# Finer start-up of the second weight unit with filler matmuls, and re-timed spare weight slots and scalar-engine work at the entry to the feed-forward blocks

A Trainium2 kernel in raw Bass, reviewed for correctness before it was run.

## The reference

~~~python
import jax, jax.numpy as jnp
from jax import lax
import numpy as np
D_MODEL = 2048
BATCH = 1
SEQ = 256
DEPTH = 1
HEAD_DIM = 128
N_HEADS_FOX = 8
N_HEADS_DIL = 8
DIL_PATTERNS = ((128, 1), (512, 4), (2048, 16))
Q_BLOCK = 128
D_FF = 5632
CONV_WIDTH = 3
EPS = 1e-6
NEG_INF = -1e30
W_FOX = N_HEADS_FOX * HEAD_DIM
W_DIL = N_HEADS_DIL * HEAD_DIM
IN_SPLITS = (W_FOX, W_FOX, W_FOX, N_HEADS_FOX, W_DIL, W_DIL, W_DIL, D_MODEL, D_MODEL)
IN_COLS = sum(IN_SPLITS)
kernel_name = "hybrid_fox_dilated_convffn"
def rms_norm(x, g):
    xf = x.astype(jnp.float32)
    y = xf * lax.rsqrt(jnp.mean(xf * xf, axis=-1, keepdims=True) + EPS)
    return (y * g.astype(jnp.float32)).astype(x.dtype)
def alibi_slopes(n_heads):
    return jnp.asarray(2.0 ** (-8.0 * np.arange(1, n_heads + 1) / n_heads), dtype=jnp.float32)
def split_heads(a, n_heads):
    b, s, _ = a.shape
    return a.reshape(b, s, n_heads, HEAD_DIM).transpose(0, 2, 1, 3)
def merge_heads(a):
    b, h, s, d = a.shape
    return a.transpose(0, 2, 1, 3).reshape(b, s, h * d)
def fox_attention(q, k, v, log_f):
    b, h, s, d = q.shape
    nb = s // Q_BLOCK
    scale = 1.0 / np.sqrt(d)
    c = jnp.cumsum(log_f, axis=-1)
    qb = q.reshape(b, h, nb, Q_BLOCK, d).transpose(2, 0, 1, 3, 4)
    cb = c.reshape(b, h, nb, Q_BLOCK).transpose(2, 0, 1, 3)
    kpos = jnp.arange(s)
    def block(args):
        n, qn, cn = args
        sc = jnp.einsum('bhqd,bhkd->bhqk', qn, k) * scale
        sc = sc + cn[..., :, None] - c[:, :, None, :]
        qpos = n * Q_BLOCK + jnp.arange(Q_BLOCK)
        sc = jnp.where(kpos[None, :] <= qpos[:, None], sc, NEG_INF)
        p = jax.nn.softmax(sc, axis=-1)
        return jnp.einsum('bhqk,bhkd->bhqd', p, v)
    o = lax.map(block, (jnp.arange(nb), qb, cb))
    return o.transpose(1, 2, 0, 3, 4).reshape(b, h, s, d)
def dilated_pattern(q, k, v, slopes, window, dil):
    b, h, s, d = q.shape
    steps = window // dil
    L = s // dil
    nb = -(-L // steps)
    Lp = nb * steps
    scale = 1.0 / np.sqrt(d)
    def to_sub(a):
        return a.reshape(b, h, L, dil, d).transpose(0, 1, 3, 2, 4)
    qs = jnp.pad(to_sub(q), ((0, 0), (0, 0), (0, 0), (0, Lp - L), (0, 0)))
    qb = qs.reshape(b, h, dil, nb, steps, d)
    def band(a):
        ap = jnp.pad(to_sub(a), ((0, 0), (0, 0), (0, 0), (steps, Lp - L), (0, 0)))
        prev = ap[:, :, :, :Lp].reshape(b, h, dil, nb, steps, d)
        cur = ap[:, :, :, steps:].reshape(b, h, dil, nb, steps, d)
        return jnp.concatenate([prev, cur], axis=4)
    kb, vb = band(k), band(v)
    sc = jnp.einsum('bhrnqd,bhrnkd->bhrnqk', qb, kb) * scale
    i = jnp.arange(steps)[:, None]
    j = jnp.arange(2 * steps)[None, :]
    dist = i + steps - j
    ksub = jnp.arange(nb)[:, None, None] * steps + j[None] - steps
    valid = (dist >= 0) & (dist <= steps) & (ksub >= 0)
    penalty = slopes[None, :, None, None, None, None] * (dil * dist).astype(jnp.float32)
    sc = jnp.where(valid, sc - penalty, NEG_INF)
    m = jnp.max(sc, axis=-1, keepdims=True)
    e = jnp.exp(sc - m)
    den = jnp.sum(e, axis=-1)
    o = jnp.einsum('bhrnqk,bhrnkd->bhrnqd', e, vb) / den[..., None]
    lse = m[..., 0] + jnp.log(den)
    def from_sub(a, tail):
        a = a.reshape((b, h, dil, Lp) + tail)[:, :, :, :L]
        perm = (0, 1, 3, 2) + tuple(range(4, 4 + len(tail)))
        return a.transpose(perm).reshape((b, h, s) + tail)
    return from_sub(o, (d,)), from_sub(lse, ())
def dilated_attention(q, k, v, slopes):
    outs, lses = [], []
    for window, dil in DIL_PATTERNS:
        o, l = dilated_pattern(q, k, v, slopes, window, dil)
        outs.append(o)
        lses.append(l)
    o = jnp.stack(outs, axis=0)
    w = jax.nn.softmax(jnp.stack(lses, axis=0), axis=0)
    return jnp.sum(w[..., None] * o, axis=0)
def qk_norm(a, g):
    af = a.astype(jnp.float32)
    af = af * lax.rsqrt(jnp.mean(af * af, axis=-1, keepdims=True) + EPS)
    return af * g.astype(jnp.float32)[None, :, None, :]
def setup_inputs(seed: int = 0) -> dict:
    key = jax.random.key(seed)
    ks = jax.random.split(key, 20)
    f32 = jnp.float32
    def nrm(k, shape, scale):
        return jax.random.normal(k, shape, f32) * scale
    return {
        "x": jax.random.normal(ks[0], (BATCH, SEQ, D_MODEL), f32),
        "g_attn": 1.0 + nrm(ks[1], (DEPTH, D_MODEL), 0.02),
        "w_in": nrm(ks[2], (DEPTH, D_MODEL, IN_COLS), D_MODEL ** -0.5),
        "b_forget": 3.0 + nrm(ks[3], (DEPTH, N_HEADS_FOX), 0.5),
        "g_q_fox": 1.0 + nrm(ks[4], (DEPTH, N_HEADS_FOX, HEAD_DIM), 0.02),
        "g_k_fox": 1.0 + nrm(ks[5], (DEPTH, N_HEADS_FOX, HEAD_DIM), 0.02),
        "g_q_dil": 1.0 + nrm(ks[6], (DEPTH, N_HEADS_DIL, HEAD_DIM), 0.02),
        "g_k_dil": 1.0 + nrm(ks[7], (DEPTH, N_HEADS_DIL, HEAD_DIM), 0.02),
        "w_br_fox": nrm(ks[8], (DEPTH, W_FOX, D_MODEL), W_FOX ** -0.5),
        "w_br_dil": nrm(ks[9], (DEPTH, W_DIL, D_MODEL), W_DIL ** -0.5),
        "w_out": nrm(ks[10], (DEPTH, D_MODEL, D_MODEL), D_MODEL ** -0.5),
        "g_ffn": 1.0 + nrm(ks[11], (DEPTH, D_MODEL), 0.02),
        "w_up": nrm(ks[12], (DEPTH, D_MODEL, 2 * D_FF), D_MODEL ** -0.5),
        "w_conv": nrm(ks[13], (DEPTH, CONV_WIDTH, 2 * D_FF), CONV_WIDTH ** -0.5),
        "b_conv": nrm(ks[14], (DEPTH, 2 * D_FF), 0.02),
        "w_down": nrm(ks[15], (DEPTH, D_FF, D_MODEL), D_FF ** -0.5),
    }
def reference(x, g_attn, w_in, b_forget, g_q_fox, g_k_fox, g_q_dil, g_k_dil,
              w_br_fox, w_br_dil, w_out, g_ffn, w_up, w_conv, b_conv, w_down):
    b, s, _ = x.shape
    offs = np.cumsum(IN_SPLITS)[:-1].tolist()
    slopes = alibi_slopes(N_HEADS_DIL)
    for l in range(DEPTH):
        h = rms_norm(x, g_attn[l])
        proj = h @ w_in[l]
        qa, ka, va, fa, qb, kb, vb, ga, gb = jnp.split(proj, offs, axis=-1)
        q_a = qk_norm(split_heads(qa, N_HEADS_FOX), g_q_fox[l])
        k_a = qk_norm(split_heads(ka, N_HEADS_FOX), g_k_fox[l])
        v_a = split_heads(va, N_HEADS_FOX).astype(jnp.float32)
        log_f = jax.nn.log_sigmoid((fa + b_forget[l]).astype(jnp.float32)).transpose(0, 2, 1)
        o_a = merge_heads(fox_attention(q_a, k_a, v_a, log_f)).astype(x.dtype)
        q_b = qk_norm(split_heads(qb, N_HEADS_DIL), g_q_dil[l])
        k_b = qk_norm(split_heads(kb, N_HEADS_DIL), g_k_dil[l])
        v_b = split_heads(vb, N_HEADS_DIL).astype(jnp.float32)
        o_b = merge_heads(dilated_attention(q_b, k_b, v_b, slopes)).astype(x.dtype)
        merged = jax.nn.sigmoid(ga) * (o_a @ w_br_fox[l]) + jax.nn.sigmoid(gb) * (o_b @ w_br_dil[l])
        x = x + merged @ w_out[l]
        h = rms_norm(x, g_ffn[l])
        u = h @ w_up[l]
        up = jnp.pad(u, ((0, 0), (CONV_WIDTH - 1, 0), (0, 0)))
        wc = w_conv[l]
        conv = sum(wc[t] * up[:, t:t + s] for t in range(CONV_WIDTH)) + b_conv[l]
        gate, val = jnp.split(conv, 2, axis=-1)
        x = x + (jax.nn.silu(gate) * val) @ w_down[l]
    return x
_drawn_inputs = setup_inputs
def setup_inputs(seed=0):
    import zlib
    import numpy as np
    out = dict(_drawn_inputs(seed))
    spreads = {}
    factors = {'g_attn': 6.108,
     'g_q_fox': 8.0,
     'g_k_fox': 8.0,
     'g_q_dil': 8.0,
     'g_k_dil': 8.0,
     'g_ffn': 3.962,
     'b_conv': 3.969}
    for name, (base, spread) in spreads.items():
        noise = np.random.default_rng([zlib.crc32(name.encode()), seed]).standard_normal(out[name].shape)
        drawn = base * np.exp(spread * noise) if base else spread * noise
        out[name] = __import__('jax').numpy.asarray(drawn.astype(out[name].dtype))
    for name, factor in factors.items():
        out[name] = (out[name] * factor).astype(out[name].dtype)
    return out
~~~

## The kernel before

This version passed the check below.

Parts that the change does not touch are left out, as marked.

~~~python
import numpy as np
from contextlib import ExitStack
import concourse.bass as bass
from concourse import mybir
P = 128
SEQ = 256
RT = SEQ // P
DM = 2048
HD = 128
NHEADS = 16
D_FF = 5632
NB = 512
KU = 2
UNIT = KU * NB
UPR = 8
KT = DM // P
RAW_SLOTS = 4
EPS = 1e-6
NEG = -1e30
GROUPS = 4
X_SLOTS = (3, 5)
WARM_UP = 9
FF0 = 31
BLOCKS = D_FF // NB
CT = NB // P
RING = 6
FF_UNIT = UPR * (FF0 - 1)
QU = 2
HK = KU * QU
GATE_UNIT = 96
PLAIN = UPR - 2 * QU
LATE = 4
STEPS = ("P3", "P1", "P7", "P6", "P5", "P2", "P4")
QX = QU + 1
FULL = 2
# ... lines 36 to 54 left out
GATES = gate_units()
GATE_LOADS = [unit for unit in GATES if unit[0] == "G"]
GATE_LOAD_AT = {unit: k for k, unit in enumerate(GATE_LOADS)}
BR_UNIT = GATE_UNIT + len(GATES)
OUT_UNIT = BR_UNIT + 4 * UPR
GATE_PARTS = ("P3", "P5", "P6")
# ... lines 61 to 72 left out
OUT_BANKS = ((6, 7), (1, 3), (0, 2))
# ... lines 74 to 102 left out
        units += some("P2", 0, 1) + some("P4", 0, 1) + some("P2", 2) + some("P4", 2)
        units += plain(0, 0) + down(2) + plain(0, 1) + down(3)
    units += [("D", BLOCKS - 2, u) for u in range(LATE - 1, UPR)]
    units += [("D", BLOCKS - 1, u) for u in range(UPR)]
    return units
FFN = ffn_units()
AT = {unit: FF_UNIT + m for m, unit in enumerate(FFN)}
UNITS = FF_UNIT + len(FFN)
LOADS = [unit for unit in FFN if unit[0] != "S"]
LOAD_AT = {unit: m for m, unit in enumerate(LOADS)}
WIDE_AT = 18
FIRST_SLOTS = (8, 9, 0, 1, 2, 3)
MORE_SLOTS = (5, 6)
NARROW_AT = WIDE_AT + 8
SLOTS = 10
SHIFTED = (12, 13, 14, 15)
def slot_of(k):
    if k < WIDE_AT:
        return FIRST_SLOTS[k % 6]
    m = (k - WIDE_AT) % 8
    return (MORE_SLOTS + FIRST_SLOTS)[m] if k < NARROW_AT or m != 1 else 4
def next_in_slot(k):
    return next((m for m in range(k + 1, len(LOADS)) if slot_of(m) == slot_of(k)), len(LOADS))
def load_count(k):
    before = raw_use(FF_UNIT - 1)[1] if slot_of(k) < RAW_SLOTS else 0
    return before + sum(slot_of(m) == slot_of(k) for m in range(k + 1))
def sums_before(i):
    return QU * 4 + sum(quarters(b) for b in range(i))
X_PLAIN = WIDE_AT + MORE_SLOTS.index(6)
PART_AT = {name: n + 1 for n, name in enumerate(STEPS)}
FA_COL = 3 * 1024
DIL_COL = FA_COL + 8
GATE_COL = DIL_COL + 3 * 1024
assert FF_UNIT == OUT_UNIT + 3 * UPR
S_ID = 0
S_GATT = S_ID + P
S_GFFN = S_GATT + KT
S_GQK = S_GFFN + KT
S_MHALF = S_GQK + 32
S_SEL = S_MHALF + 8
S_WC = S_SEL + 8
S_BC = S_WC + 3 * 88
S_BF = S_BC + 88
S_SLOPE = S_BF + 8
S_N = S_SLOPE + 8
WF_PAD = P - 16
C_U = 0
C_M = C_U + P
C_MASK = C_M + P
C_ND = C_MASK + 3 * P
C_CNT = C_ND + 3 * P
C_N = C_CNT + 3 * P
def decoder_layer(nc, x, x_t, smalls, consts, w_in, w_fox, w_dil, w_out, w_up, w_down, decay_dram, out):
    f32 = mybir.dt.float32
    f32r = mybir.dt.float32r
    ALU = mybir.AluOpType
    ACT = mybir.ActivationFunctionType
    AX = mybir.AxisListType
# ... lines 161 to 167 left out
    with ctx:
        def sb(name, shape, dt=f32):
            return ctx.enter_context(nc.sbuf_tensor(name, shape, dt))
        def sem(name):
            return ctx.enter_context(nc.semaphore(name))
# ... lines 173 to 192 left out
        acc = ctx.enter_context(nc.psum_tensor("acc", [P, 8, 512], f32))
# ... lines 194 to 269 left out
        xrs2 = st[:, 88:90]
        nrs2 = st[:, 92:94]
        mx, nmx, den, rden = st[:, 24:26], st[:, 26:28], st[:, 28:30], st[:, 30:32]
        xss, xms, xrs = st[:, 32:34], st[:, 34:36], st[:, 36:38]
        ssp = st[:, 40:48]
        fz, fb, fn = (forget[:, i, :] for i in range(3))
        slope = st[:, 64:65]
        lf_keep = st[:, 48:64]
        x_in = [sem(f"x_in{r}") for r in range(RT)]
        xt_in = [sem(f"xt_in{u}") for u in range(UPR)]
        smalls_in, consts_in, wf_in, x_again, out_done = (
            sem("smalls_in"), sem("consts_in"), sem("wf_in"), sem("x_again"), sem("out_done"))
        first_tile, gains_in, tile_high, tile_split, warm_data = (
            sem("first_tile"), sem("gains_in"), sem("tile_high"), sem("tile_split"), sem("warm_data"))
        w_loaded = [sem(f"w_loaded{s}") for s in range(SLOTS)]
        x_loaded = [sem(f"x_loaded{q}") for q in range(QX)]
        y_loaded = [sem(f"y_loaded{q}") for q in range(QX)]
        x_summed = [sem(f"x_summed{q}") for q in range(QX)]
        y_summed = [sem(f"y_summed{q}") for q in range(QX)]
        hi_done, lo_done, used = sem("hi_done"), sem("lo_done"), sem("unit_used")
        sums_x, ms_x, rs_x, rs_x8 = sem("sums_x"), sem("ms_x"), sem("rs_x"), sem("rs_x8")
        h_hi, h_lo, ident_in, pad_done, rs_scaled = (
            sem("h_hi"), sem("h_lo"), sem("ident_in"), sem("pad_done"), sem("rs_scaled"))
        sq_ready, ms_ready, rs_ready, qn_done = sem("sq_ready"), sem("ms_ready"), sem("rs_ready"), sem("qn_done")
        qkt_ready, qkt_done, act_evac = sem("qkt_ready"), sem("qkt_done"), sem("act_evac")
# ... lines 295 to 334 left out
        def _(sp):
            def load(R, u, src):
                n = UPR * R + u
                if n == RAW_SLOTS:
                    sp.wait_ge(tile_split, KU)
                elif n > RAW_SLOTS:
                    sp.wait_ge(lo_done, n - RAW_SLOTS)
                s = u % RAW_SLOTS
                sp.dma_start(raw[:, s, :].rearrange("p (k n) -> p k n", k=KU), src).then_inc(w_loaded[s], 16)
            def round_of(R, w, col):
                for u in range(UPR):
                    load(R, u, w[:, KU * u:KU * u + KU, col:col + NB])
            def load_late(n, src):
                if n >= BR_UNIT + RAW_SLOTS:
                    sp.wait_ge(lo_done, n - RAW_SLOTS)
                s = raw_use(n)[0]
                sp.dma_start(raw[:, s, :].rearrange("p (k n) -> p k n", k=KU), src).then_inc(w_loaded[s], 16)
            def br_tile(m):
                c, u = m // 4 % 4, m % 4
# ... lines 354 to 357 left out
            def load_gate(k):
                _, c, side, j = GATE_LOADS[k]
                to = raw[:, k % RAW_SLOTS, :].rearrange("p (k n) -> p k n", k=KU)
                sp.dma_start(to, gate_tile(side, c, 2 * QU + j)).then_inc(w_loaded[k % RAW_SLOTS], 16)
            def load_gate_b11(c, q):
                to = raw_x[:, q, :].rearrange("p (k n) -> p k n", k=KU)
# ... lines 364 to 376 left out
            def load_b22(i, q):
                sp.dma_start(y_at[q], up_tile(1, i, second_pair(q))).then_inc(y_loaded[q], 16)
            def load_unit(unit):
                s = slot_of(LOAD_AT[unit])
                to = raw_at[s]
# ... lines 382 to 384 left out
                    src = w_down[unit[1], unit[2], :, :]
                else:
                    _, c, u = unit
                    src = w_out_v[:, KU * u:KU * u + KU, NB * c:NB * c + NB]
                    to = to.rearrange("p (k n) -> p k n", k=KU)
                sp.dma_start(to, src).then_inc(w_loaded[s], 16)
            for u in range(UPR):
                k = slice(KU * u, KU * u + KU)
                if u == 0:
                    sp.dma_start(raw[:, 0, 0:NB], w_in_v[:, 0, 0:NB]).then_inc(first_tile, 16)
                    sp.dma_start(xt[:, k, :], x_t[:, k, :]).then_inc(xt_in[0], 16)
                    sp.dma_start(raw[:, 0, NB:2 * NB], w_in_v[:, 1, 0:NB]).then_inc(w_loaded[0], 16)
                else:
                    sp.dma_start(xt[:, k, :], x_t[:, k, :]).then_inc(xt_in[u], 16)
                    load(0, u, w_in_v[:, k, 0:NB])
            sp.dma_start(xr[:, 0, :], x_rows[:, 0, :]).then_inc(x_in[0], 16)
            for u in range(UPR):
                load(1, u, w_in_v[:, KU * u:KU * u + KU, 1024:1024 + NB])
                if u == 1:
                    sp.dma_start(xr[:, 1, :], x_rows[:, 1, :]).then_inc(x_in[1], 16)
            sp.dma_start(smalls_sb[:, S_WC:S_N], smalls[:, S_WC:S_N]).then_inc(smalls_in, 16)
            for g in range(GROUPS):
                base = (0 if g < 2 else DIL_COL) + (g % 2) * NB
                for m in range(3):
                    if 3 * g + m > 1:
# ... lines 410 to 415 left out
            for k in range(RAW_SLOTS):
                sp.wait_ge(lo_done, GATE_UNIT - RAW_SLOTS + k)
                load_gate(k)
            for n, unit in enumerate(GATES, GATE_UNIT):
                if unit[0] == "G":
                    k = GATE_LOAD_AT[unit] + RAW_SLOTS
                    sp.wait_ge(lo_done, n)
                    if k < len(GATE_LOADS):
                        load_gate(k)
# ... lines 425 to 429 left out
                if name == "P5":
                    sp.wait_ge(lo_done, n)
                    load_gate_b21(c, q)
                elif name == "P2" and c < 3:
                    sp.wait_ge(t4_added, QU * c + q + 1)
                    load_gate_b11(c + 1, q)
                elif name == "P4" and c < 3:
                    sp.wait_ge(lo_done, n)
                    load_gate_b22(c + 1, q)
            for m in range(RAW_SLOTS, 4 * UPR):
# ... lines 440 to 445 left out
                load_b22(0, q)
            for q in range(QU):
                load_b11(0, q)
            sp.wait_ge(o_lo, NHEADS)
            for k in range(2):
                load_unit(LOADS[k])
            for k in range(RAW_SLOTS):
                sp.wait_ge(lo_done, FF_UNIT - RAW_SLOTS + k)
                load_unit(LOADS[2 + k])
            for n, unit in enumerate(FFN, FF_UNIT):
                if unit[0] != "S":
                    k = next_in_slot(LOAD_AT[unit])
                    if unit == ("U", 0, 1, 1):
                        sp.wait_ge(part_lo, PART_AT["P5"])
                        sp.wait_ge(plain_lo, 2)
                        for m in range(WIDE_AT, WIDE_AT + len(MORE_SLOTS)):
                            load_unit(LOADS[m])
                    if k < len(LOADS) and LOAD_AT[unit] not in SHIFTED:
                        sp.wait_ge(lo_done, n)
                        load_unit(LOADS[k])
                    continue
                _, i, name, q = unit
                if unit == ("S", 1, "P6", 0):
                    sp.wait_ge(lo_done, n)
                    for k in SHIFTED:
                        load_unit(LOADS[next_in_slot(k)])
                elif unit == ("S", 1, "P2", 0):
                    sp.wait_ge(more_lo, len(STEPS))
                    load_unit(LOADS[NARROW_AT + 1])
                if name == "P5":
                    sp.wait_ge(lo_done, n)
                    load_b21(i, q)
                elif name == "P2" and i + 1 < BLOCKS:
                    if i >= FULL and q == 0:
                        sp.wait_ge(t4_added, QU * 4 + i - FULL + 1)
                    else:
                        sp.wait_ge(lo_done, n)
                    load_b11(i + 1, q)
                    if i == FULL - 1 and q == QU - 1:
                        sp.wait_ge(lo_done, AT[LOADS[X_PLAIN]])
                        load_b11(FULL, QU)
                elif name == "P4" and i + 1 < BLOCKS:
                    sp.wait_ge(lo_done, n)
                    load_b22(i + 1, q)
                    if i == FULL - 1 and q == QU - 1:
                        sp.wait_ge(more_lo, len(STEPS))
                        load_b22(FULL, QU)
            for c in range(4):
                for r in range(RT):
                    sp.wait_ge(d_added, 8 * (BLOCKS - 1) + 2 * c + r + 1)
                    sp.dma_start(out_rows[:, r, c * NB:(c + 1) * NB], xr[:, r, c * NB:(c + 1) * NB])\
                        .then_inc(out_done, 16)
            sp.wait_ge(out_done, 16 * 4 * RT)
        @block.tensor
        def _(pe):
            def rows_unit(n, act, kts, banks, first, last, row0=None):
                pe.wait_ge(lo_done, n)
                s = n % RING
                for r in range(RT):
# ... lines 505 to 512 left out
                    if row0 is not None and r == 0:
                        mm.then_inc(row0, 1)
                mm.then_inc(used, 1)
            def plain_unit(n, act, kts, o0, o1, u0_wait):
                pe.wait_ge(lo_done, n)
                s = n % RING
                for r, o in enumerate((o0, o1)):
                    if r == 1 and u0_wait:
                        pe.wait_ge(u0_copied, u0_wait)
                    for k, kt in enumerate(kts):
# ... lines 523 to 528 left out
                        mm = nc.tensor.matmul(o, lhsT=a_l, rhs=w_hi[:, s, k, :], start=False,
                                              stop=kt == KT - 1, skip_group_check=True)
                mm.then_inc(used, 1)
            def product_unit(n, name, q, o, first, last):
                pe.wait_ge(lo_done, n)
                s = n % RING
                for k in range(KU):
# ... lines 536 to 541 left out
                    mm = nc.tensor.matmul(o, lhsT=a_l, rhs=w_hi[:, s, k, :], start=False, stop=last and k == KU - 1,
                                          skip_group_check=True)
                mm.then_inc(used, 1)
            def transpose_block(src, banks, ready):
                for b in range(2):
                    for j in range(2):
# ... lines 548 to 571 left out
            def attend_values(h, v0, v1):
# ... lines 573 to 576 left out
                nc.tensor.matmul(bank[6][:, P:SEQ], lhsT=v1, rhs=prob_t[:, 2 * P:3 * P],
                                 start=False, stop=True).then_inc(o_ready, 1)
            def first_unit(banks):
                for kt in range(KU):
                    pe.wait_ge(tile_split, kt + 1)
                    pe.wait_ge(h_lo, kt + 1)
                    for r in range(RT):
                        a_h = actA[:, kt, r * P:(r + 1) * P]
                        a_l = actA[:, kt, SEQ + r * P:SEQ + (r + 1) * P]
                        nc.tensor.matmul(banks[r][:, :], lhsT=a_h, rhs=w_hi[:, 0, kt, :], start=kt == 0, stop=False)
                        nc.tensor.matmul(banks[r][:, :], lhsT=a_h, rhs=w_lo[:, 0, kt, :], start=False, stop=False)
                        mm = nc.tensor.matmul(banks[r][:, :], lhsT=a_l, rhs=w_hi[:, 0, kt, :], start=False, stop=False)
                mm.then_inc(used, 1)
            pe.wait_ge(warm_data, 1)
            for _ in range(WARM_UP):
                nc.tensor.matmul(bank[7][:, :], lhsT=actB[:, KT - 1, 0:P], rhs=actB[:, KT - 1, :], start=True, stop=True)
            for g in range(GROUPS):
                turned = turned_at(g)
                for m in range(3):
                    R = 3 * g + m
                    banks = bank[2 * (R % 2):2 * (R % 2) + 2]
                    if R >= 2:
                        before = R - 2
                        if before % 3 == 2:
                            pe.wait_ge(act_evac, before // 3 + 1)
                        else:
                            pe.wait_ge(qn_done, 2 * (before // 3) + before % 3 + 1)
                    for u in range(UPR):
                        if R == 0 and u == 0:
                            first_unit(banks)
                        else:
                            if R == 0:
                                pe.wait_ge(h_lo, KU * u + 2)
                            rows_unit(UPR * R + u, actA, (KU * u, KU * u + 1), banks, u == 0, u == UPR - 1)
                        slot = UPR * m + u
                        j, at = slot // 6, slot % 6
                        h = 4 * (g - 1) + j
                        if g > 0 and at == 1:
                            if j == 0:
                                pe.wait_ge(qkt_done, 4 * g)
                                pe.wait_ge(act_evac, g)
                            attend_scores(q_of(g - 1)[:, j, :], lambda a, b: k_of(g - 1)[:, j, a:b])
                        elif g > 0 and at == turn_slot(g):
# ... lines 620 to 625 left out
                        if g == 0 and slot == 15:
                            pe.wait_ge(wf_split, 2)
                            pe.wait_ge(pad_done, 1)
                            for kt in range(KT):
                                mm = nc.tensor.matmul(bank[6][:, :], lhsT=wf[:, 16 * kt:16 * kt + P],
                                                      rhs=actA[:, kt, :], start=kt == 0, stop=kt == KT - 1)
                            mm.then_inc(fa_ready, 1)
                        if g == 0 and slot == 20:
                            pe.wait_ge(lf_ready, 1)
# ... lines 635 to 637 left out
                            nc.tensor.matmul(bank[5][0:8, P:SEQ], lhsT=lf_keep[:, 8:16], rhs=upper, start=False,
                                             stop=True).then_inc(decay_summed, 1)
                        if g == 0 and slot == 17:
                            pe.wait_ge(fa_out, 1)
                            for r in range(RT):
                                for n in range(2):
                                    col = SEQ * n + r * P
                                    mm = nc.tensor.matmul(bank[5][:, 8 * r:8 * r + 8], lhsT=fa_t[:, col:col + P],
                                                          rhs=smalls_sb[0:16, S_SEL:S_SEL + 8],
                                                          start=n == 0, stop=n == 1)
                            mm.then_inc(fa_rows, 1)
            pe.wait_ge(qn_done, 2 * GROUPS)
            def gate_product(n, c, name, q):
# ... lines 651 to 668 left out
                o = bank[{"P3": second_bank, "P1": 0, "P7": 7, "P6": 0, "P5": 0, "P2": first_bank, "P4": 3}[name]]
                pe.wait_ge(lo_done, n)
                s = n % RING
                for k in range(KU):
# ... lines 673 to 874 left out
        def _(act):
# ... lines 876 to 939 left out
            def out_high(h):
# ... lines 941 to 943 left out
                else:
                    nc.scalar.activation(actB[:, h, 0:SEQ], bank[6][:, 0:SEQ], ACT.Copy).then_inc(o_hi, 1)
            def merged_high(c):
                for b in range(2):
                    act.wait_ge(mt_ready, 2 * c + b + 1)
                    kt = 4 * c + 2 * b
                    nc.scalar.activation(actA[:, kt:kt + 2, 0:SEQ],
                                         bank[4 + b][:, :].rearrange("p (j s) -> p j s", j=2),
                                         ACT.Copy).then_inc(mt_hi, 1)
            def x2_squares(c):
                act.wait_ge(x2_done, c + 1)
                if c:
                    act.wait_ge(x2_sq, RT * c)
                for r in range(RT):
                    nc.scalar.activation(gate[r], xr[:, r, c * NB:(c + 1) * NB], ACT.Square,
                                         accum_out=ssp[:, 4 * r + c:4 * r + c + 1]).then_inc(x2_sq, 1)
            def x2t_copy(c, banks):
                for b in range(2):
                    act.wait_ge(x2t_ready, 2 * c + b + 1)
# ... lines 963 to 991 left out
            act.dma_start(smalls_sb[:, S_GATT:S_GFFN], smalls[:, S_GATT:S_GFFN]).then_inc(gains_in, 16)
            act.wait_ge(warm, 1)
            nc.scalar.activation(st[:, 90:91], st[:, 91:92], ACT.Square).then_inc(warm, 1)
            for u in range(UPR):
                if u > 0:
                    act.wait_ge(xt_in[u], 16)
                for kt in (KU * u, KU * u + 1):
                    if u == 0:
                        act.wait_ge((first_tile, w_loaded[0])[kt], 16)
                        nc.scalar.activation(w_hi[:, 0, kt, :], raw[:, 0, kt * NB:(kt + 1) * NB], ACT.Copy)\
                            .then_inc(tile_high, 1)
                        if kt == 0:
                            act.wait_ge(gains_in, 16)
                            act.wait_ge(xt_in[0], 16)
                    nc.scalar.activation(actA[:, kt, 0:SEQ], xt[:, kt, :], ACT.Copy,
                                         scale=smalls_sb[:, S_GATT + kt:S_GATT + kt + 1]).then_inc(h_hi, 1)
                if 0 < u < RING:
                    high(u)
                if u == 3:
                    act.dma_start(smalls_sb[:, 0:S_GATT], smalls[:, 0:S_GATT]).then_inc(ident_in, 16)
                    act.dma_start(smalls_sb[:, S_GFFN:S_WC], smalls[:, S_GFFN:S_WC]).then_inc(ident_in, 16)
            act.wait_ge(ident_in, 32)
            for g in range(GROUPS):
                turned = turned_at(g) if g else {11: (0, 0), 12: (0, 1), 20: (1, 0), 22: (1, 1)}
                for m in range(3):
                    R = 3 * g + m
                    pair = 2 * (R % 2)
                    for u in range(UPR):
                        high(UPR * R + u + RING)
# ... lines 1021 to 1061 left out
                        elif g == 3 and slot == 19:
                            act.wait_ge(h_made, 6)
                            act.wait_ge(used, UPR * 11 + 2)
                            nc.scalar.activation(gate_quarter(0, 1, 0), h_of[1], ACT.Copy).then_inc(h_part_hi, 1)
                        elif g == 3 and slot == 20:
                            for half in range(2):
# ... lines 1068 to 1185 left out
            def scaled(part, r):
                act.wait_ge(rs_x, 2)
                nc.scalar.activation(part, part, ACT.Copy, scale=xrs2[:, r:r + 1]).then_inc(up_scaled, 1)
            def gate_silu(i):
                act.wait_ge(conv_done, 2 * i + 1)
                if i:
                    act.wait_ge(a_lo, i)
                nc.scalar.activation(silu, conv, ACT.Silu).then_inc(silu_done, 1)
            def hidden_high(i):
                act.wait_ge(a_ready, i + 1)
# ... lines 1196 to 1199 left out
                else:
                    act.wait_ge(used, AT["O", 3, UPR - 1] + 1)
                nc.scalar.activation(hidden_of(i)[:, :, 0:SEQ], silu, ACT.Copy).then_inc(a_hi, 1)
            def running_sum(n, unit):
                i = unit[1]
# ... lines 1205 to 1215 left out
                elif unit == ("S", i, "P5", quarters(i) - 1):
# ... lines 1217 to 1219 left out
                    else:
                        act.wait_ge(part_lo, len(STEPS) - 1)
                        act.wait_ge(x2_sq, RT * 4)
                    nc.scalar.activation(gate[0], bank[0][:, :], ACT.Copy, scale=xrs2[:, 0:1] if i else 1.0)\
                        .then_inc(u0_copied, 1)
                elif unit == ("U", i, 1, plain_units(i) - 1):
                    act.wait_ge(used, n + 1)
                    if i == 0:
                        act.wait_ge(rs_x, 2)
                    nc.scalar.activation(gate[1], bank[0][:, :], ACT.Copy, scale=xrs2[:, 1:2]).then_inc(u1_copied, 1)
            for n, unit in enumerate(FFN, FF_UNIT):
                running_sum(n, unit)
                if unit == ("S", 0, "P5", QU - 1):
                    x2t_copy(3, bank[4:6])
                    plain_high(3)
                elif unit == ("S", 1, "P1", QU - 1):
                    newest_tap(0, 1)
                high(n + RING)
                if unit[0] == "D":
                    if unit == ("D", BLOCKS - 2, LATE - 1):
                        newest_tap(BLOCKS - 1, 1)
                    elif unit == ("D", BLOCKS - 2, LATE):
                        hidden_high(BLOCKS - 1)
                    elif unit[2] == 6 and unit[1] < BLOCKS - 2:
                        hidden_high(unit[1] + 1)
                    elif unit[2] == 2 and FULL <= unit[1] + 1 < BLOCKS:
                        gate_silu(unit[1] + 1)
                    continue
                if unit[0] == "O":
                    u = unit[2]
                    if u == 2:
                        x2t_copy(2, bank[4:6])
                    elif u == 3:
                        part_high("P5")
                    elif u == 5:
                        part_high("P2")
                        plain_high(2)
                    elif u == 6:
                        part_high("P4")
                    elif u == 7:
                        x2_squares(3)
                        act.wait_ge(warm, 2)
                        nc.scalar.activation(st[:, 91:92], st[:, 90:91], ACT.Silu)
                    continue
                if unit[0] == "U":
                    _, i, side, j = unit
                    if i == 0 and side == 1 and j == 1:
                        act.wait_ge(u0_copied, 1)
                        scaled(gate[0], 0)
                    elif i == 0 and side == 0 and j == 0:
                        act.wait_ge(v_copied, 1)
                        scaled(val[0], 0)
                        scaled(val[1], 1)
                    if side == 0 and j == 2:
                        gate_silu(i)
# ... lines 1275 to 1289 left out
        def _(dve):
            def low(n):
# ... lines 1292 to 1300 left out
                else:
                    _, i, name, q = FFN[n - FF_UNIT]
                    src = (x_at if name in ("P1", "P5", "P2") else y_at)[q]
                dve.wait_ge(hi_done, n)
                nc.vector.tensor_tensor(w_lo[:, n % RING, :, :], src.rearrange("p (k n) -> p k n", k=KU),
                                        w_hi[:, n % RING, :, :].bitcast(f32), ALU.subtract).then_inc(lo_done, 1)
                if (GATE_UNIT <= n < BR_UNIT and GATES[n - GATE_UNIT][2] == "P2"
                        or n >= FF_UNIT and FFN[n - FF_UNIT][2] == "P2" and q == 0 and i >= FULL):
                    dve.wait_ge(lo_done, n)
                    nc.vector.tensor_tensor(y_at[q], y_at[q], x_at[q], ALU.add).then_inc(t4_added, 1)
                elif (n >= FF_UNIT and FFN[n - FF_UNIT][2] == "P7"
                      or GATE_UNIT <= n < BR_UNIT and GATES[n - GATE_UNIT][2] == "P7"):
                    dve.wait_ge(lo_done, n)
                    nc.vector.tensor_tensor(y_at[q], y_at[q], x_at[q], ALU.add).then_inc(t2_added, 1)
            def softmax_head(h, bias, dil):
# ... lines 1316 to 1343 left out
            def out_low(h):
                dve.wait_ge(o_hi, h + 1 if h < 10 else h - 1)
                nc.vector.tensor_tensor(actB[:, h, SEQ:2 * SEQ], bank[6][:, 0:SEQ], actB[:, h, 0:SEQ].bitcast(f32),
                                        ALU.subtract).then_inc(o_lo, 1)
            def merged_low(c):
                for b in range(2):
                    dve.wait_ge(mt_hi, 2 * c + b + 1)
                    kt = 4 * c + 2 * b
                    nc.vector.tensor_tensor(actA[:, kt:kt + 2, SEQ:2 * SEQ],
                                            bank[4 + b][:, :].rearrange("p (j s) -> p j s", j=2),
                                            actA[:, kt:kt + 2, 0:SEQ].bitcast(f32),
                                            ALU.subtract).then_inc(mt_lo, 1)
            def scaled_low(dst_src, kt, bank_half, gains, done):
                dst, src = dst_src
# ... lines 1358 to 1360 left out
            def part_low(name):
                dve.wait_ge(part_hi, PART_AT[name])
                hi, lo, part = part_of(name)[:, :, 0:P].bitcast(f32), part_of(name)[:, :, P:2 * P], fp32_part[name]
                if name == "P1":
                    nc.vector.scalar_tensor_tensor(out=lo, in0=part, scalar=-1.0, in1=hi, op0=ALU.mult,
                                                   op1=ALU.subtract).then_inc(part_lo, 1)
                else:
                    nc.vector.tensor_tensor(lo, part, hi, ALU.subtract).then_inc(part_lo, 1)
            def plain_low(c):
                dve.wait_ge(plain_hi, c - 1)
                to = actB if c == 3 else actA
                nc.vector.tensor_tensor(to[:, 4 * c:4 * c + 4, SEQ:2 * SEQ], x2t[:, 4 * c:4 * c + 4, :],
                                        to[:, 4 * c:4 * c + 4, 0:SEQ].bitcast(f32), ALU.subtract)\
                    .then_inc(plain_lo, 1)
            def more_low(name):
                dve.wait_ge(more_hi, PART_AT[name])
                hi, lo, part = more_of(name)[:, :, 0:P].bitcast(f32), more_of(name)[:, :, P:2 * P], fp32_more[name]
                if name == "P1":
                    nc.vector.scalar_tensor_tensor(out=lo, in0=part, scalar=-1.0, in1=hi, op0=ALU.mult,
                                                   op1=ALU.subtract).then_inc(more_lo, 1)
                else:
                    nc.vector.tensor_tensor(lo, part, hi, ALU.subtract).then_inc(more_lo, 1)
            def make_more():
                n1, n2, s3, n4 = (fp32_more[name] for name in ("P5", "P6", "P7", "P3"))
                dve.wait_ge(x2t_done, 12)
                dve.wait_ge(part_lo, len(STEPS))
                nc.vector.tensor_tensor(n1, m21, m22, ALU.subtract).then_inc(more_made, 1)
                dve.wait_ge(more_made, 1)
                nc.vector.tensor_tensor(n2, m11, n1, ALU.subtract).then_inc(more_made, 1)
                nc.vector.tensor_tensor(s3, m11, m21, ALU.subtract).then_inc(more_made, 1)
                dve.wait_ge(more_made, 3)
                nc.vector.tensor_tensor(n4, m12, n2, ALU.subtract).then_inc(more_made, 1)
            def make_sums():
                n1, n2, s3, n4 = (fp32_part[name] for name in ("P5", "P6", "P7", "P3"))
                dve.wait_ge(x2t_done, 8)
                nc.vector.tensor_tensor(n1, a21, a22, ALU.subtract).then_inc(part_made, 1)
                dve.wait_ge(part_made, 1)
                nc.vector.tensor_tensor(n2, a11, n1, ALU.subtract).then_inc(part_made, 1)
                nc.vector.tensor_tensor(s3, a11, a21, ALU.subtract).then_inc(part_made, 1)
                dve.wait_ge(part_made, 3)
                nc.vector.tensor_tensor(n4, a12, n2, ALU.subtract).then_inc(part_made, 1)
            dve.wait_ge(gains_in, 16)
            for u in range(UPR):
                for kt in (KU * u, KU * u + 1):
                    if u == 0:
                        dve.wait_ge(tile_high, kt + 1)
                        nc.vector.tensor_tensor(w_lo[:, 0, kt, :], raw[:, 0, kt * NB:(kt + 1) * NB],
                                                w_hi[:, 0, kt, :].bitcast(f32), ALU.subtract).then_inc(tile_split, 1)
                    dve.wait_ge(h_hi, kt + 1)
                    scaled_low((actA[:, kt, SEQ:2 * SEQ], actA[:, kt, 0:SEQ]), kt, xt[:, kt, :], S_GATT, h_lo)
                if 0 < u < RING:
                    low(u)
            def normalise(nth):
                pair = 2 * ((3 * (nth // 2) + nth % 2) % 2)
                dve.wait_ge(rs_ready, nth + 1)
                nc.vector.tensor_tensor(rs8x, rs8, xrs8, ALU.mult).then_inc(rs_scaled, 1)
                dve.wait_ge(rs_scaled, nth + 1)
                for r in range(RT):
                    t = nc.vector.tensor_tensor(
                        tmp[:, r, :].rearrange("p (j d) -> p j d", j=4),
                        bank[pair + r][:, :].rearrange("p (j d) -> p j d", j=4),
                        rs8x[:, 4 * r:4 * r + 4].rearrange("p (j a) -> p j a", a=1).broadcast_to([P, 4, HD]), ALU.mult)
                t.then_inc(qn_done, 1)
# ... lines 1424 to 1426 left out
            def quarters(slot):
# ... lines 1428 to 1436 left out
                elif slot == 12:
                    dve.wait_ge(h_made, 4)
                    nc.vector.tensor_tensor(x22, x21, x22, ALU.subtract).then_inc(h_made, 1)
                elif slot == 13:
                    dve.wait_ge(h_made, 5)
                    nc.vector.tensor_tensor(x21, x11, x21, ALU.subtract).then_inc(h_made, 1)
                elif slot == 14:
                    dve.wait_ge(h_made, 6)
                    nc.vector.tensor_tensor(x11, x11, x22, ALU.subtract).then_inc(h_made, 1)
                elif slot == 15:
                    dve.wait_ge(h_made, 7)
                    nc.vector.tensor_tensor(x12, x12, x11, ALU.subtract).then_inc(h_made, 1)
                elif slot in (18, 19, 20):
                    name, part, n_hi = {18: ("P5", x22, 1), 19: ("P6", x11, 2), 20: ("P3", x12, 3)}[slot]
# ... lines 1451 to 1454 left out
                elif slot == 21:
                    dve.wait_ge(h_part_hi, 4)
                    nc.vector.tensor_tensor(gate_quarter(0, 1, 1), x21, gate_quarter(0, 1, 0).bitcast(f32),
                                            ALU.subtract).then_inc(h_part_lo, 1)
            dve.wait_ge(ident_in, 32)
            for g in range(GROUPS):
                for m in range(3):
                    R = 3 * g + m
# ... lines 1463 to 1833 left out
def kernel(x, g_attn, w_in, b_forget, g_q_fox, g_k_fox, g_q_dil, g_k_dil, w_br_fox, w_br_dil, w_out, g_ffn,
# ... lines 1835 to 1861 left out
    aps = [nc.dram_tensor(n, a.shape, f32, kind="ExternalInput").ap() for n, a in arrays.items()]
    aps.append(nc.dram_tensor("decay", (8, SEQ), f32, kind="Internal").ap())
    aps.append(nc.dram_tensor("out", (1, SEQ, DM), f32, kind="ExternalOutput").ap())
# ... lines 1865 to 1868 left out
~~~

## The change

The change shortens two stalls. At the start, the second weight unit arrives, is split and is multiplied one k-tile at a time, and `keep_warm(FILL)` keeps the tensor engine busy between the first two units. At the entry to the feed-forward part, the two spare raw slots swap order so that each is loaded once its own memory is free. The last x2 squares and the Silu table warm-up leave the last output-projection unit for later points, so that the scalar engine can go on preparing weights meanwhile.

~~~diff
--- before.py
+++ after.py
@@ -19,8 +19,9 @@
 NEG = -1e30
 GROUPS = 4
 X_SLOTS = (3, 5)
 WARM_UP = 9
+FILL = 5
 FF0 = 31
 BLOCKS = D_FF // NB
 CT = NB // P
 RING = 6
@@ -111,17 +112,17 @@
 LOADS = [unit for unit in FFN if unit[0] != "S"]
 LOAD_AT = {unit: m for m, unit in enumerate(LOADS)}
 WIDE_AT = 18
 FIRST_SLOTS = (8, 9, 0, 1, 2, 3)
-MORE_SLOTS = (5, 6)
+MORE_SLOTS = (6, 5)
 NARROW_AT = WIDE_AT + 8
 SLOTS = 10
 SHIFTED = (12, 13, 14, 15)
 def slot_of(k):
     if k < WIDE_AT:
         return FIRST_SLOTS[k % 6]
     m = (k - WIDE_AT) % 8
-    return (MORE_SLOTS + FIRST_SLOTS)[m] if k < NARROW_AT or m != 1 else 4
+    return (MORE_SLOTS + FIRST_SLOTS)[m] if k < NARROW_AT or m else 4
 def next_in_slot(k):
     return next((m for m in range(k + 1, len(LOADS)) if slot_of(m) == slot_of(k)), len(LOADS))
 def load_count(k):
     before = raw_use(FF_UNIT - 1)[1] if slot_of(k) < RAW_SLOTS else 0
@@ -278,8 +279,9 @@
         x_in = [sem(f"x_in{r}") for r in range(RT)]
         xt_in = [sem(f"xt_in{u}") for u in range(UPR)]
         smalls_in, consts_in, wf_in, x_again, out_done = (
             sem("smalls_in"), sem("consts_in"), sem("wf_in"), sem("x_again"), sem("out_done"))
+        second_tile = sem("second_tile")
         first_tile, gains_in, tile_high, tile_split, warm_data = (
             sem("first_tile"), sem("gains_in"), sem("tile_high"), sem("tile_split"), sem("warm_data"))
         w_loaded = [sem(f"w_loaded{s}") for s in range(SLOTS)]
         x_loaded = [sem(f"x_loaded{q}") for q in range(QX)]
@@ -393,8 +395,12 @@
                 if u == 0:
                     sp.dma_start(raw[:, 0, 0:NB], w_in_v[:, 0, 0:NB]).then_inc(first_tile, 16)
                     sp.dma_start(xt[:, k, :], x_t[:, k, :]).then_inc(xt_in[0], 16)
                     sp.dma_start(raw[:, 0, NB:2 * NB], w_in_v[:, 1, 0:NB]).then_inc(w_loaded[0], 16)
+                elif u == 1:
+                    sp.dma_start(xt[:, k, :], x_t[:, k, :]).then_inc(xt_in[1], 16)
+                    sp.dma_start(raw[:, 1, 0:NB], w_in_v[:, KU, 0:NB]).then_inc(second_tile, 16)
+                    sp.dma_start(raw[:, 1, NB:2 * NB], w_in_v[:, KU + 1, 0:NB]).then_inc(w_loaded[1], 16)
                 else:
                     sp.dma_start(xt[:, k, :], x_t[:, k, :]).then_inc(xt_in[u], 16)
                     load(0, u, w_in_v[:, k, 0:NB])
             sp.dma_start(xr[:, 0, :], x_rows[:, 0, :]).then_inc(x_in[0], 16)
@@ -454,13 +460,11 @@
                 load_unit(LOADS[2 + k])
             for n, unit in enumerate(FFN, FF_UNIT):
                 if unit[0] != "S":
                     k = next_in_slot(LOAD_AT[unit])
-                    if unit == ("U", 0, 1, 1):
+                    if unit == ("U", 0, 1, 3):
                         sp.wait_ge(part_lo, PART_AT["P5"])
-                        sp.wait_ge(plain_lo, 2)
-                        for m in range(WIDE_AT, WIDE_AT + len(MORE_SLOTS)):
-                            load_unit(LOADS[m])
+                        load_unit(LOADS[WIDE_AT])
                     if k < len(LOADS) and LOAD_AT[unit] not in SHIFTED:
                         sp.wait_ge(lo_done, n)
                         load_unit(LOADS[k])
                     continue
@@ -470,9 +474,9 @@
                     for k in SHIFTED:
                         load_unit(LOADS[next_in_slot(k)])
                 elif unit == ("S", 1, "P2", 0):
                     sp.wait_ge(more_lo, len(STEPS))
-                    load_unit(LOADS[NARROW_AT + 1])
+                    load_unit(LOADS[NARROW_AT])
                 if name == "P5":
                     sp.wait_ge(lo_done, n)
                     load_b21(i, q)
                 elif name == "P2" and i + 1 < BLOCKS:
@@ -480,8 +484,11 @@
                         sp.wait_ge(t4_added, QU * 4 + i - FULL + 1)
                     else:
                         sp.wait_ge(lo_done, n)
                     load_b11(i + 1, q)
+                    if i == 0 and q == QU - 1:
+                        sp.wait_ge(plain_lo, 2)
+                        load_unit(LOADS[WIDE_AT + 1])
                     if i == FULL - 1 and q == QU - 1:
                         sp.wait_ge(lo_done, AT[LOADS[X_PLAIN]])
                         load_b11(FULL, QU)
                 elif name == "P4" and i + 1 < BLOCKS:
@@ -586,11 +593,29 @@
                         nc.tensor.matmul(banks[r][:, :], lhsT=a_h, rhs=w_hi[:, 0, kt, :], start=kt == 0, stop=False)
                         nc.tensor.matmul(banks[r][:, :], lhsT=a_h, rhs=w_lo[:, 0, kt, :], start=False, stop=False)
                         mm = nc.tensor.matmul(banks[r][:, :], lhsT=a_l, rhs=w_hi[:, 0, kt, :], start=False, stop=False)
                 mm.then_inc(used, 1)
+            def second_unit(banks):
+                for k in range(KU):
+                    kt = KU + k
+                    if k == 0:
+                        pe.wait_ge(tile_split, KU + 1)
+                    else:
+                        pe.wait_ge(lo_done, 1)
+                    pe.wait_ge(h_lo, kt + 1)
+                    for r in range(RT):
+                        a_h = actA[:, kt, r * P:(r + 1) * P]
+                        a_l = actA[:, kt, SEQ + r * P:SEQ + (r + 1) * P]
+                        nc.tensor.matmul(banks[r][:, :], lhsT=a_h, rhs=w_hi[:, 1, k, :], start=False, stop=False)
+                        nc.tensor.matmul(banks[r][:, :], lhsT=a_h, rhs=w_lo[:, 1, k, :], start=False, stop=False)
+                        mm = nc.tensor.matmul(banks[r][:, :], lhsT=a_l, rhs=w_hi[:, 1, k, :], start=False, stop=False)
+                mm.then_inc(used, 1)
+            def keep_warm(count):
+                for _ in range(count):
+                    nc.tensor.matmul(bank[7][:, :], lhsT=actB[:, KT - 1, 0:P], rhs=actB[:, KT - 1, :], start=True,
+                                     stop=True)
             pe.wait_ge(warm_data, 1)
-            for _ in range(WARM_UP):
-                nc.tensor.matmul(bank[7][:, :], lhsT=actB[:, KT - 1, 0:P], rhs=actB[:, KT - 1, :], start=True, stop=True)
+            keep_warm(WARM_UP)
             for g in range(GROUPS):
                 turned = turned_at(g)
                 for m in range(3):
                     R = 3 * g + m
@@ -603,8 +628,11 @@
                             pe.wait_ge(qn_done, 2 * (before // 3) + before % 3 + 1)
                     for u in range(UPR):
                         if R == 0 and u == 0:
                             first_unit(banks)
+                            keep_warm(FILL)
+                        elif R == 0 and u == 1:
+                            second_unit(banks)
                         else:
                             if R == 0:
                                 pe.wait_ge(h_lo, KU * u + 2)
                             rows_unit(UPR * R + u, actA, (KU * u, KU * u + 1), banks, u == 0, u == UPR - 1)
@@ -1004,9 +1032,15 @@
                             act.wait_ge(gains_in, 16)
                             act.wait_ge(xt_in[0], 16)
                     nc.scalar.activation(actA[:, kt, 0:SEQ], xt[:, kt, :], ACT.Copy,
                                          scale=smalls_sb[:, S_GATT + kt:S_GATT + kt + 1]).then_inc(h_hi, 1)
-                if 0 < u < RING:
+                    if kt == KU:
+                        act.wait_ge(second_tile, 16)
+                        nc.scalar.activation(w_hi[:, 1, 0, :], raw[:, 1, 0:NB], ACT.Copy).then_inc(tile_high, 1)
+                    elif kt == KU + 1:
+                        act.wait_ge(w_loaded[1], 16)
+                        nc.scalar.activation(w_hi[:, 1, 1, :], raw[:, 1, NB:2 * NB], ACT.Copy).then_inc(hi_done, 1)
+                if 1 < u < RING:
                     high(u)
                 if u == 3:
                     act.dma_start(smalls_sb[:, 0:S_GATT], smalls[:, 0:S_GATT]).then_inc(ident_in, 16)
                     act.dma_start(smalls_sb[:, S_GFFN:S_WC], smalls[:, S_GFFN:S_WC]).then_inc(ident_in, 16)
@@ -1234,8 +1268,13 @@
                     plain_high(3)
                 elif unit == ("S", 1, "P1", QU - 1):
                     newest_tap(0, 1)
                 high(n + RING)
+                if unit == ("S", 0, "P5", QU - 1):
+                    x2_squares(3)
+                elif unit == ("U", 0, 1, 0):
+                    act.wait_ge(warm, 2)
+                    nc.scalar.activation(st[:, 91:92], st[:, 90:91], ACT.Silu)
                 if unit[0] == "D":
                     if unit == ("D", BLOCKS - 2, LATE - 1):
                         newest_tap(BLOCKS - 1, 1)
                     elif unit == ("D", BLOCKS - 2, LATE):
@@ -1255,12 +1294,8 @@
                         part_high("P2")
                         plain_high(2)
                     elif u == 6:
                         part_high("P4")
-                    elif u == 7:
-                        x2_squares(3)
-                        act.wait_ge(warm, 2)
-                        nc.scalar.activation(st[:, 91:92], st[:, 90:91], ACT.Silu)
                     continue
                 if unit[0] == "U":
                     _, i, side, j = unit
                     if i == 0 and side == 1 and j == 1:
@@ -1407,9 +1442,17 @@
                         nc.vector.tensor_tensor(w_lo[:, 0, kt, :], raw[:, 0, kt * NB:(kt + 1) * NB],
                                                 w_hi[:, 0, kt, :].bitcast(f32), ALU.subtract).then_inc(tile_split, 1)
                     dve.wait_ge(h_hi, kt + 1)
                     scaled_low((actA[:, kt, SEQ:2 * SEQ], actA[:, kt, 0:SEQ]), kt, xt[:, kt, :], S_GATT, h_lo)
-                if 0 < u < RING:
+                    if kt == KU:
+                        dve.wait_ge(tile_high, KU + 1)
+                        nc.vector.tensor_tensor(w_lo[:, 1, 0, :], raw[:, 1, 0:NB], w_hi[:, 1, 0, :].bitcast(f32),
+                                                ALU.subtract).then_inc(tile_split, 1)
+                    elif kt == KU + 1:
+                        dve.wait_ge(hi_done, 1)
+                        nc.vector.tensor_tensor(w_lo[:, 1, 1, :], raw[:, 1, NB:2 * NB], w_hi[:, 1, 1, :].bitcast(f32),
+                                                ALU.subtract).then_inc(lo_done, 1)
+                if 1 < u < RING:
                     low(u)
             def normalise(nth):
                 pair = 2 * ((3 * (nth // 2) + nth % 2) % 2)
                 dve.wait_ge(rs_ready, nth + 1)
~~~

## The check

The check is the build for the chip, then a run in the instruction-level simulator with its race detector on. The run must end, and the outputs must be finite and agree with the reference within bounds. The ways it can end:

A. it passes
B. a data race: two accesses to the same memory (SBUF, PSUM or DRAM) that nothing orders, a PSUM bank conflict among them
C. a semaphore race: a wait that different increments can meet, or an increment or clear that is not ordered with a wait and can change what the wait sees
D. deadlock or hang: instructions wait on each other for ever, whether the build finds the cycle, the simulator stops, or the run times out
E. NaN or inf turns up in an output or on the way
F. wrong values: finite, but they differ from the reference by more than the check allows
G. a read of memory that was never written or still holds another tile's data, or an access out of bounds
H. the build refuses the kernel: no space, an operand or instruction that the hardware rules do not allow, or a check of the builder such as low-precision accumulation
I. the chip stops the program with an error

## The review, before the run

**Second unit at start-up.** SP puts the halves of `raw[:, 1]` on `second_tile` and `w_loaded[1]`, so `w_loaded[1]` still rises by 16 for unit 1.
- ACT raises `tile_high` to 3, then `hi_done` to 1. DVE waits for `KU + 1` = 3 and for 1, then raises `tile_split` to 3 and `lo_done` to 1.
- `high` and `low` now start at `1 < u`, so unit n still corresponds to `lo_done` = n.
- Reuse of raw slot 1 (n = 5) waits for `lo_done` ≥ 1. DVE's in-order completion covers the first half, and DVE has already waited for both ACT reads. Slot 0 still waits for `tile_split` ≥ 2. Safe.
- `second_unit` waits for `tile_split` 3, `lo_done` 1 and `h_lo` 3 and 4, and raises `used` once. Safe.

**Filler matmuls.** They repeat the warm-up's operands and write only `bank[7]`, while the open group is in banks 0 and 1. Any visible use of `bank[7]` or `actB[:, KT - 1]` comes much later. Low risk.

**Spare slots.** Load 18 now takes slot 6, 19 takes 5, 26 takes 4 and 27 takes 5.
- `X_PLAIN` follows to 18, so `load_b11(FULL, QU)` still waits for the last plain user of slot 6.
- `next_in_slot(18)` is `len(LOADS)`, `next_in_slot(19)` is 27, and 26 is loaded explicitly after `more_lo` 7. `load_count` is derived from the same function, so the counts agree.
- Load 18 no longer waits for `plain_lo` 2. The aliasing is not shown. The swap suggests that slot 5 is the one needing that wait. This is a modest race risk.

**Moved x2 squares: the least trusted place.** `x2_squares(c)` raises `x2_sq` by `RT` = 2, and its own guard `act.wait_ge(x2_sq, RT * c)` confirms that count. After c = 0, 1, 2 the value is 6. Only `x2_squares(3)` brings it to 8.

In the old order that call sat at output unit `u == 7`, ahead of the "P5" units of block 0. The new order calls it at `("S", 0, "P5", QU - 1)`, after `high(n + RING)`. The same loop iteration begins with `running_sum(n, unit)`.

For block 0, `quarters(0)` is `QU`, so `running_sum` takes its branch `unit == ("S", i, "P5", quarters(i) - 1)` on this very unit. There the untouched lines say `act.wait_ge(part_lo, len(STEPS) - 1)` and `act.wait_ge(x2_sq, RT * 4)`, then copy `bank[0]` into `gate[0]`. The omitted condition above that `else` is almost certainly a test of `i`, since the copy uses `scale=xrs2[:, 0:1] if i else 1.0`.

ACT therefore waits for `x2_sq` ≥ 8 while it stands at 6. The two missing increments belong to instructions later in ACT's own stream, and nothing else shown raises `x2_sq`. ACT never moves again.

The stall spreads:
- `u0_copied` stays 0, so PE stops in `plain_unit` at `pe.wait_ge(u0_copied, u0_wait)`.
- `hi_done` freezes at the look-ahead already issued, so DVE's `low` stops and `lo_done` with it.
- SP's waits on `lo_done` and finally on `d_added` are never met.

The wait cannot simply be dropped. `x2_squares` writes its discarded squares to `gate[r]`. Run after the copy, it would overwrite the u0 sum in `gate[0]`, which `scaled(gate[0], 0)` reads at `("U", 0, 1, 1)`. The wait protects that buffer, and the move puts the squares on the wrong side of it.

**Silu warm-up.** It moves to `("U", 0, 1, 0)` and waits for `warm` ≥ 2, which was reached at start-up. Harmless.

**Numerics.** Operands, products and dtypes are unchanged. Start-up sums add the same terms, and no new unwritten memory is read.

Chances: A 4%, B 4%, C 1%, D 87%, E 1%, F 2%, G 0.5%, H 0.4%, I 0.1%.

Forecast: D.

## The result

The version deadlocked.

~~~text
DeadlockException: Deadlock detected!
simulate(): machine quiescent with 56 timeline(s) still parked — deadlock:
  core 0 I-11735: parked on SemWait { wait: SyncWait { sync_type: semaphore, id: 196, ant_name: Some("plain_hi"), wait_mode: sem_ge_imm, wait_value: Some(2), wait_reg: None }, receive_overhead_ns: 7 }
  core 0 I-11737: parked on DeviceAcquire { device: Engine { engine: DVE, component: WAIT_STAGE }, role: OTHER, parts: DeviceParts { mask: 65535, mode: 0 } }
  core 0 I-11739: parked on DeviceAcquire { device: Engine { engine: DVE, component: WAIT_STAGE }, role: OTHER, parts: DeviceParts { mask: 65535, mode: 0 } }
  core 0 I-11741: parked on DeviceAcquire { device: Engine { engine: DVE, component: WAIT_STAGE }, role: OTHER, parts: DeviceParts { mask: 65535, mode: 0 } }
  core 0 I-11743: parked on DeviceAcquire { device: Engine { engine: DVE, component: WAIT_STAGE }, role: OTHER, parts: DeviceParts { mask: 65535, mode: 0 } }
  core 0 I-11745: parked on DeviceAcquire { device: Engine { engine: DVE, component: WAIT_STAGE }, role: OTHER, parts: DeviceParts { mask: 65535, mode: 0 } }
  core 0 I-11747: parked on DeviceAcquire { device: Engine { engine: DVE, component: WAIT_STAGE }, role: OTHER, parts: DeviceParts { mask: 65535, mode: 0 } }
  core 0 I-11749: parked on DeviceAcquire { device: Engine { engine: DVE, component: WAIT_STAGE }, role: OTHER, parts: DeviceParts { mask: 65535, mode: 0 } }
  core 0 I-11751: parked on DeviceAcquire { device: Engine { engine: DVE, component: WAIT_STAGE }, role: OTHER, parts: DeviceParts { mask: 65535, mode: 0 } }
  core 0 I-13189: parked on SemWait { wait: SyncWait { sync_type: semaphore, id: 147, ant_name: Some("ms_x"), wait_mode: sem_ge_imm, wait_value: Some(2), wait_reg: None }, receive_overhead_ns: 35 }
  core 0 I-13191: parked on DeviceAcquire { device: Engine { engine: Pool, component: WAIT_STAGE }, role: OTHER, parts: DeviceParts { mask: 65535, mode: 0 } }
  core 0 I-4408: parked on DeviceAcquire { device: Engine { engine: PE, component: WAIT_STAGE }, role: OTHER, parts: DeviceParts { mask: 65535, mode: 0 } }
  core 0 I-4408: parked on SemWait { wait: SyncWait { sync_type: semaphore, id: 201, ant_name: Some("u0_copied"), wait_mode: sem_ge_imm, wait_value: Some(1), wait_reg: None }, receive_overhead_ns: 29 }
  core 0 I-4409: parked on DeviceAcquire { device: Engine { engine: PE, component: WAIT_STAGE }, role: OTHER, parts: DeviceParts { mask: 65535, mode: 0 } }
  core 0 I-4410: parked on DeviceAcquire { device: Engine { engine: PE, component: WAIT_STAGE }, role: OTHER, parts: DeviceParts { mask: 65535, mode: 0 } }
[cut]
~~~

## The repair

A later version passed the same check. Against the failing version:

~~~diff
--- before.py
+++ after.py
@@ -974,22 +974,25 @@
             def merged_high(c):
                 for b in range(2):
                     act.wait_ge(mt_ready, 2 * c + b + 1)
                     kt = 4 * c + 2 * b
                     nc.scalar.activation(actA[:, kt:kt + 2, 0:SEQ],
                                          bank[4 + b][:, :].rearrange("p (j s) -> p j s", j=2),
                                          ACT.Copy).then_inc(mt_hi, 1)
             def x2_squares(c):
                 act.wait_ge(x2_done, c + 1)
-                if c:
+                if c == 3:
+                    act.wait_ge(part_lo, 4)
+                elif c:
                     act.wait_ge(x2_sq, RT * c)
                 for r in range(RT):
-                    nc.scalar.activation(gate[r], xr[:, r, c * NB:(c + 1) * NB], ACT.Square,
+                    nc.scalar.activation(gate[r] if c < 3 else sum_at(2 + r).rearrange("p k s -> p (k s)"),
+                                         xr[:, r, c * NB:(c + 1) * NB], ACT.Square,
                                          accum_out=ssp[:, 4 * r + c:4 * r + c + 1]).then_inc(x2_sq, 1)
             def x2t_copy(c, banks):
                 for b in range(2):
                     act.wait_ge(x2t_ready, 2 * c + b + 1)
                     for j in range(2):
                         kt = 4 * c + 2 * b + j
                         nc.scalar.activation(x2t[:, kt, :], banks[b][:, j * SEQ:(j + 1) * SEQ], ACT.Copy,
                                              scale=smalls_sb[:, S_GFFN + kt:S_GFFN + kt + 1]).then_inc(x2t_done, 1)
             def part_high(name):
@@ -1247,19 +1250,19 @@
                     act.wait_ge(used, n + 1)
                     nc.scalar.activation(val[1], bank[0][:, :], ACT.Copy, scale=nrs2[:, 1:2] if i else -1.0)\
                         .then_inc(v_copied, 1)
                 elif unit == ("S", i, "P5", quarters(i) - 1):
                     act.wait_ge(used, n + 1)
                     if i:
                         act.wait_ge(gate_ready, i)
                     else:
                         act.wait_ge(part_lo, len(STEPS) - 1)
-                        act.wait_ge(x2_sq, RT * 4)
+                        act.wait_ge(x2_sq, RT * 3)
                     nc.scalar.activation(gate[0], bank[0][:, :], ACT.Copy, scale=xrs2[:, 0:1] if i else 1.0)\
                         .then_inc(u0_copied, 1)
                 elif unit == ("U", i, 1, plain_units(i) - 1):
                     act.wait_ge(used, n + 1)
                     if i == 0:
                         act.wait_ge(rs_x, 2)
                     nc.scalar.activation(gate[1], bank[0][:, :], ACT.Copy, scale=xrs2[:, 1:2]).then_inc(u1_copied, 1)
             for n, unit in enumerate(FFN, FF_UNIT):
                 running_sum(n, unit)
~~~

## Which parts matter

Each of these was run through the same check:

- only the part of the repair at lines 983 to 986 (from `if c:`) of the failing version: deadlocked, as before
- only the part of the repair at lines 1256 to 1256 (from `act.wait_ge(x2_sq, RT * 4)`) of the failing version: gave wrong values ("output 0 (1, 256, 2048): relative error 4.665e-01 (under 2e-2 is asked for); farthest at (0, 93, 120): -39.93456268310547 for 14.382238388061523")

## Why

The fault is an ordering cycle inside the scalar engine's own stream, made by moving `x2_squares(3)`.

In code order, each FFN loop iteration on ACT starts with `running_sum(n, unit)`. On `("S", 0, "P5", QU - 1)` this reaches `act.wait_ge(x2_sq, RT * 4)`. Later in the same iteration come `x2t_copy(3, bank[4:6])`, `plain_high(3)`, `high(n + RING)` and the newly placed `x2_squares(3)`. So the waiter stands first and the holder behind it.

`RT` is 2, and `x2_squares` raises `x2_sq` once per `r`. Chunks 0 to 2 give 6, and the wait asks for 8. The last two increments belong to `x2_squares(3)`, which ACT cannot reach. Before the change, the call sat at `u == 7` of the output units and came earlier.

The visible parked waits fit this:
- PE waits for `u0_copied` at 1. That increment is on the `gate[0]` copy right after the blocked wait.
- DVE waits for `plain_hi` at 2. This is `plain_low(3)`, whose `dve.wait_ge(plain_hi, c - 1)` needs `plain_high(3)`, also behind the blocked wait.
- Pool waits for `ms_x` at 2. The lines that raise it are left out; a dependence on the missing squares is likely but not shown.

ACT's own parked line does not appear in the part of the list before the cut, so its position is derived from the code and the runs.

The repair at line 1256 of the failing version, `act.wait_ge(x2_sq, RT * 3)`, removes the deadlock. It asks for 6, which ACT's earlier calls have already supplied. The part at lines 983 to 986 alone still deadlocked. Line 1256 alone ran to the end but gave wrong values, with a relative error of 4.665e-01.

The reason is the old destination. `x2_squares` discards its squares into `gate[r]`. Once it runs after the copy, it overwrites the block-0 sum in `gate[0]` before `scaled(gate[0], 0)` reads it at `("U", 0, 1, 1)`. `gate[1]` is filled later, by the copy that raises `u1_copied`, so the damage expected is in `gate[0]`.

The part at lines 983 to 986 sends chunk 3's squares to `sum_at(2 + r)` instead. Only the sums in `accum_out` are wanted, so the destination may change. Both parts are needed, and together they cure the fault: chunk 3's squares no longer have to come before the copy, and the wait for 6 still keeps the squares of chunks 0 to 2 before it.

The new `act.wait_ge(part_lo, 4)` appears meant to guard the reused sum memory. ACT has already waited for `part_lo` at `len(STEPS) - 1` = 6 in `running_sum`, so in program order it adds no delay. No run tests leaving it out. `sum_at` is not shown, so which parts lie there is not settled.

The start-up split, `keep_warm(FILL)`, the slot swap and the Silu move are untouched by the repair, which passes with them in place. They have nothing to do with this failure.

## On a chip

The same hang would be expected on a chip. The Trainium skill's "PSUM — Partial Sum Buffer" describes the ScalarE queue as strict FIFO, and "Debugging Trainium Hangs" lists unsatisfiable semaphore waits as a cause of kernel hangs that end in an execution timeout. No chip run is shown.

## The review in hindsight

The review named the cause and the right letter. The deciding step was to set the moved call against the start of the same loop iteration and count: "ACT therefore waits for `x2_sq` ≥ 8 while it stands at 6." The two runs of parts agree with this: the program gets past a wait for 6 and still deadlocks with the wait for 8.

Its remark that "The wait cannot simply be dropped" was also borne out. Lowering the count alone gave wrong values, as its account of `gate[0]` being overwritten implies.

One detail of the spread was incomplete: `hi_done` and `low` do stop with ACT, but the wait that holds DVE is a different one. It said "`hi_done` freezes at the look-ahead already issued, so DVE's `low` stops". The tool shows DVE parked on `plain_hi` at 2. `plain_high(3)` stands in the same ACT iteration, after `running_sum` and `x2t_copy(3, bank[4:6])`, so a stop in `plain_low(3)` could have been suspected from the code shown, though the place of that call in DVE's stream is left out. Pool's wait on `ms_x` was not mentioned, but the lines behind it are left out.

## What to carry to other kernels

When a call that raises a semaphore is moved later in one engine's stream, list every wait on that semaphore in the same stream and check that none whose count needs the moved increments now stands ahead of it, helpers called at the top of the same iteration included. Before lowering such a wait to get past the hang, ask which buffer it protected. Here the lower count alone turned the deadlock into wrong values, and the repair that passed also gave the moved write another destination.
